# A change to a kernel

A Trainium2 kernel in Tile. Each change is traced through the code before it is run; then its result is given, and at the end why.

## The inputs

From the reference program:

~~~python
D_MODEL = 1024
BATCH = 1
SEQ = 256
DEPTH = 2
GRID_W = 64
CTX_LEN = 256
EPS = 1e-6
N_MOD = 9
MIX_W = D_MODEL
POOL_W = MIX_W // 4
GLA_W = MIX_W // 4
ATT_W = MIX_W // 4
FNET_W = MIX_W - POOL_W - GLA_W - ATT_W
POOL_WINDOWS = (2, 4, 8, 16)
POOL_GW = POOL_W // len(POOL_WINDOWS)
GLA_HEADS = 4
GLA_DV = GLA_W // GLA_HEADS
GLA_DK = GLA_DV // 2
GLA_RANK = 16
GLA_TAU = 16.0
GLA_CHUNK = 64
ATT_HD = 64
ATT_QH = ATT_W // ATT_HD
ATT_KVH = 2
ATT_GROUP = ATT_QH // ATT_KVH
ROPE_FREQS = ATT_HD // 4
ROPE_THETA = 10000.0
Q_BLOCK = 128
FNET_HEADS = 4
FNET_HD = FNET_W // FNET_HEADS
D_FF = 2816
PROJ_SIZES = (POOL_W,
              GLA_HEADS * GLA_DK, GLA_HEADS * GLA_DK, GLA_W, GLA_RANK, GLA_RANK, GLA_W,
              ATT_QH * ATT_HD, ATT_KVH * ATT_HD, ATT_KVH * ATT_HD,
              FNET_W)
D_IN = sum(PROJ_SIZES)
kernel_name = 'hybrid_parallel_group_diffusion_block'
_drawn_inputs = setup_inputs
def setup_inputs(seed: int = 0) -> dict:
    key = jax.random.key(seed)
    ks = jax.random.split(key, 24)
    f32 = jnp.float32
    L, D = DEPTH, D_MODEL
    def nrm(k, shape, s):
        return jax.random.normal(k, shape, f32) * s
    return {
        'x': nrm(ks[0], (BATCH, SEQ, D), 1.0),
        'c': nrm(ks[1], (BATCH, D), 1.0),
        'ctx': nrm(ks[2], (BATCH, CTX_LEN, D), 1.0),
        'c_ctx': nrm(ks[3], (D,), 1.0),
        'w_mod': nrm(ks[4], (L, D, N_MOD * D), 0.5 * D ** -0.5),
        'b_mod': nrm(ks[5], (L, N_MOD * D), 0.01),
        'norm_g': 1.0 + nrm(ks[6], (L, 3, D), 0.02),
        'ffn_wg': nrm(ks[7], (L, 2, D, D_FF), D ** -0.5),
        'ffn_wu': nrm(ks[8], (L, 2, D, D_FF), D ** -0.5),
        'ffn_wd': nrm(ks[9], (L, 2, D_FF, D), D_FF ** -0.5),
        'w_in': nrm(ks[10], (L, D, D_IN), D ** -0.5),
        'w_out': nrm(ks[11], (L, MIX_W, D), MIX_W ** -0.5),
        'pool_w': nrm(ks[12], (L, len(POOL_WINDOWS), POOL_GW, POOL_GW), POOL_GW ** -0.5),
        'pool_scale': 1.0 + nrm(ks[13], (L, POOL_W), 0.1),
        'gla_wa': nrm(ks[14], (L, 2, GLA_RANK, GLA_HEADS * GLA_DK), GLA_RANK ** -0.5),
        'gla_ba': nrm(ks[15], (L, 2, GLA_HEADS * GLA_DK), 0.1),
        'gla_norm': 1.0 + nrm(ks[16], (L, GLA_DV), 0.02),
        'att_qnorm': 1.0 + nrm(ks[17], (L, ATT_HD), 0.02),
        'att_knorm': 1.0 + nrm(ks[18], (L, ATT_HD), 0.02),
        'fnet_w': nrm(ks[19], (L, FNET_W, FNET_W), FNET_W ** -0.5),
        'final_norm': 1.0 + nrm(ks[20], (D,), 0.02),
    }
def setup_inputs(seed=0):
    import zlib
    import numpy as np
    out = dict(_drawn_inputs(seed))
    spreads = {}
    factors = {'b_mod': 4.073,
     'norm_g': 5.725,
     'pool_scale': 2.929,
     'gla_ba': 8.0,
     'gla_norm': 8.0,
     'att_qnorm': 8.0,
     'att_knorm': 8.0,
     'final_norm': 2.955}
    for name, (base, spread) in spreads.items():
        noise = np.random.default_rng([zlib.crc32(name.encode()), seed]).standard_normal(out[name].shape)
        drawn = base * np.exp(spread * noise) if base else spread * noise
        out[name] = __import__('jax').numpy.asarray(drawn.astype(out[name].dtype))
    for name, factor in factors.items():
        out[name] = (out[name] * factor).astype(out[name].dtype)
    return out
~~~

## The kernel

This version passes the check below. Parts that the changes do not touch are left out, as marked.

~~~python
from contextlib import ExitStack
import numpy as np
import concourse.bass as bass
import concourse.tile as tile
from concourse import mybir
from concourse._compat import with_exitstack
F32 = mybir.dt.float32
F32R = mybir.dt.float32r
U8 = mybir.dt.uint8
AF = mybir.ActivationFunctionType
ALU = mybir.AluOpType
AX = mybir.AxisListType
PSUM = bass.MemoryType.PSUM
P = 128
D = 1024
KB = D // P
NL = 256
T = 512
EPS = 1e-6
DFF = 2816
PARTS = ((0, 8), (8, 8), (16, 6))
LEVELS = (64, 32, 16, 8, 4, 2, 1)
CONST_COLS = (("trif", 128), ("trib", 128), ("strf", 128), ("strb", 128), ("hm", 256))
MIXC = sum(n for _, n in CONST_COLS)
# ... lines 25 to 49 left out
    sc = 1.0 / np.sqrt(256.0 * 64.0)
# ... lines 51 to 67 left out
    lm = np.zeros((P, len(LEVELS), P), np.float32)
# ... lines 69 to 73 left out
def backbone_kernel(ctx: ExitStack, tc: tile.TileContext, a: dict, out: bass.AP):
    nc = tc.nc
    V, A, TE, SY = nc.vector, nc.scalar, nc.tensor, nc.sync
    cpool = ctx.enter_context(tc.tile_pool(name="cpool", bufs=1))
    wpool = ctx.enter_context(tc.tile_pool(name="wpool", bufs=3))
    npool = ctx.enter_context(tc.tile_pool(name="npool", bufs=1))
    ps = ctx.enter_context(tc.tile_pool(name="ps", bufs=1, space=PSUM))
    uid = [0]
    def nm(s):
        uid[0] += 1
        return f"{s}_{uid[0]}"
    DENSE_BANKS = {"mm": (0, 1, 2), "pa": (3, 4), "sc": (5,), "pt": (6,), "aux": (7,)}
    MIXER_BANKS = {"mm": (0, 1), "pa": (2, 3), "sc": (4, 5), "pt": (6,), "aux": (7,)}
    banks = dict(DENSE_BANKS)
    taken = {}
    def bank(tag="mm", lab="b"):
        own = banks[tag]
        taken[tag] = taken.get(tag, -1) + 1
        return ps.tile([P, 512], F32, tag=f"bank{own[taken[tag] % len(own)]}", name=nm(lab), bufs=1)
    GQ = nc.gpsimd
    base = cpool.tile([P, 6 * P], F32, name="base")
# ... lines 95 to 98 left out
    mhalf = cpool.tile([P, 8], F32, name="mhalf")
    V.memset(mhalf, -0.5)
    oneb = cpool.tile([P, 1], F32, name="oneb")
    V.memset(oneb, 1.0)
    xT = cpool.tile([P, KB, T], F32, name="xT")
    modT = [cpool.tile([P, 9, KB, 2], F32, name=f"modT{l}") for l in range(2)]
    gsc = [cpool.tile([P, 3, KB, 2], F32, name=f"gsc{l}") for l in range(2)]
    gate = [cpool.tile([P, 2, KB, 2], F32, name=f"gate{l}") for l in range(2)]
    scc = cpool.tile([P, KB, 2], F32, name="scc")
    vt = [cpool.tile([P, P], F32, name=f"vt{i}") for i in range(2)]
    def conditioning(sp):
        crow = sp.tile([16, P], F32, name="crow")
        SY.dma_start(crow[0:8, :], a["c"].rearrange("o (r q) -> (o r) q", q=P))
        SY.dma_start(crow[8:16, :], a["c_ctx"].rearrange("(r q) -> r q", q=P))
        A.activation(scc[:, 0, 0:1], oneb, AF.Silu)
        pt = bank("aux", lab="pt")
        TE.transpose(pt[:, 0:16], crow, ident[0:16, 0:16])
        A.activation(scc, pt[:, 0:16].rearrange("p (v k) -> p k v", v=2), AF.Silu)
    def small_vectors(sp):
        vrow = [sp.tile([P, P], F32, name=f"vrow{l}") for l in range(2)]
# ... lines 119 to 131 left out
    def load_tokens(sp, tiles):
        n_ = 0
        ss = sp.tile([P, 4], F32, name="ss0")
        junk = sp.tile([P, D], F32, tag="mh", name="junk", bufs=3)
# ... lines 136 to 149 left out
    class First:
        def __init__(self, sp, raws):
            self.sp, self.raws = sp, raws
            self.cp = sp.tile([P, KB, P], F32R, name="cparts")
            V.memset(self.cp.bitcast(F32), 0.0)
            cv = self.cp[:, :, 0:4].rearrange("p k (v h) -> p k v h", h=2)
            A.copy(cv[:, :, :, 0], scc)
            V.tensor_tensor(cv[:, :, :, 1], scc, cv[:, :, :, 0].bitcast(F32), ALU.subtract)
        def load(self, kb):
            raw = self.raws[kb // 2 % 2][:, kb % 2]
            for m in range(2):
                SY.dma_start(raw[:, :, m * P:(m + 1) * P],
                             a["w_mod"][0, :, m * D + kb * P:m * D + (kb + 1) * P].rearrange("(k p) c -> p k c", p=P))
            return raw
        def make(self, kb, raw):
# ... lines 165 to 167 left out
            for q in range(2):
                hi = self.sp.tile([P, 4, 256], F32R, tag="mh", name=nm("mh"), bufs=3)
                lo = self.sp.tile([P, 4, 256], F32R, tag="ml", name=nm("ml"), bufs=3)
# ... lines 171 to 176 left out
            mrow = self.sp.tile([4, 256], F32, tag="mrow", name=nm("mrow"), bufs=2)
# ... lines 178 to 181 left out
            msum = self.sp.tile([P, 2, 2], F32, tag="msum", name=nm("msum"), bufs=2)
# ... lines 183 to 191 left out
    nx = {"raw": 2, "hi": 2}
    def pick(tag, nb, own):
        if own is None:
            turn[tag] += 1
            own = not xtra or turn[tag] % (nb + nx[tag]) < nb
        if own or not xtra:
            return dict(pool=wpool, tag=tag, bufs=nb)
        return dict(pool=xtra[-1], tag="x" + tag, bufs=nx[tag])
    def rawtile(own=None):
        k = pick("raw", 2, own)
        return k.pop("pool").tile([P, 8, 256], F32, name=nm("raw"), **k)
    def wload(src, n, own=None, pin=False):
        raw = rawtile(own)
        ins = SY.dma_start(raw[:, 0:n, 0:src.shape[1]], src.rearrange("(k p) c -> p k c", p=P))
        if pin:
            tc.keep_in_program_order(ins)
        return raw
    def wtiles(own=None):
        k = pick("hi", 3, own)
        pool, tag = k.pop("pool"), k.pop("tag")
        return (pool.tile([P, 8, P], F32R, tag=tag, name=nm("hi"), **k),
                pool.tile([P, 8, P], F32R, tag=tag + "l", name=nm("lo"), **k))
    def wsplit(raw, n, c0, own=None, pin=False):
        hi, lo = wtiles(own)
        i0 = A.copy(hi[:, 0:n, :], raw[:, 0:n, c0:c0 + P])
        i1 = V.tensor_tensor(lo[:, 0:n, :], raw[:, 0:n, c0:c0 + P], hi[:, 0:n, :].bitcast(F32), ALU.subtract)
        if pin:
            tc.keep_in_program_order(i0)
            tc.keep_in_program_order(i1)
        return hi, lo
    def ffn_raw(l, i, kind, f2, own=None, pin=False):
        w = a["ffn_wg" if kind == "g" else "ffn_wu"][l, i]
        return wload(w[:, f2 * 256:f2 * 256 + 256], KB, own, pin)
    def ffn_first(l, i):
        raws = {(k, 0): ffn_raw(l, i, k, 0, True) for k in ("g", "u")}
        return raws, {(k, f): wsplit(raws[k, 0], KB, f * P, True) for k, f in (("g", 0), ("u", 0), ("g", 1))}
    def mix_first(l):
        wi = a["w_in"][l]
        raw_r = wload(wi[:, 768:800], KB, True)
        raw_qk = wload(wi[:, 256:512], KB, True)
        rw = wtiles(True)[0]
        A.copy(rw[:, :, 0:32], raw_r[:, :, 0:32])
        V.tensor_tensor(rw[:, :, 32:64], raw_r[:, :, 0:32], rw[:, :, 0:32].bitcast(F32), ALU.subtract)
        return rw, [wsplit(raw_qk, KB, c, True) for c in (0, P)]
    def mm3(o, whl, ahl, kbs, n, tok0=0, first=True, last=True, k0=0):
        wh, wl = whl
        ah, al = ahl
        for q, kb in enumerate(kbs):
            st = first and q == 0
            sp_ = last and q == len(kbs) - 1
            mh = ah[:, k0 + kb, tok0:tok0 + n]
            TE.matmul(o, wh[:, kb, :], mh, start=st, stop=False)
            TE.matmul(o, wh[:, kb, :], al[:, k0 + kb, tok0:tok0 + n], start=False, stop=False)
            TE.matmul(o, wl[:, kb, :], mh, start=False, stop=sp_)
    def mod_finish(l, m0, m1, nv=2):
        for m in range(m0, m1):
            if m in (1, 4, 7):
                g = m // 3
                V.scalar_tensor_tensor(gsc[l][:, g, :, 0:nv], modT[l][:, m, :, 0:nv], 1.0,
                                       vt[l][:, 72 + 8 * g:80 + 8 * g, None].broadcast_to((P, KB, nv)),
                                       op0=ALU.add, op1=ALU.mult)
            if m in (2, 8):
                V.tensor_scalar_mul(gate[l][:, m // 6, :, 0:nv], modT[l][:, m, :, 0:nv], 0.5)
    class Mods:
        def __init__(self, pool, l, m0, m1):
            self.pool, self.l, self.m0, self.m1 = pool, l, m0, m1
            self.red = pool.tile([P, 9, 2, 32], F32, tag=f"red{m0}", name=nm("red"))
            self.steps = self._steps()
        def nvec(self, m):
            return 1 if self.l == 1 and m >= 5 else 2
        def _steps(self):
            l = self.l
            for m in range(self.m0, self.m1):
                nv = self.nvec(m)
                acc = [self.pool.tile([P, D], F32, tag=f"acc{v}", name=nm("acc")) for v in range(nv)]
                for kb in range(KB):
                    wm = self.pool.tile([P, D], F32, tag="wmb", name=nm("wmb"), bufs=2)
# ... lines 269 to 279 left out
                for v in range(nv):
                    tr = self.pool.tile([P, D], F32, tag="tr", name=nm("tr"))
# ... lines 282 to 298 left out
            yield
        def run(self, n=1):
            for _ in range(n):
                if next(self.steps, "end") == "end":
                    return False
            return True
    def rsqrt(out, ps, tmp, scale):
        n = out.shape[-1]
        V.tensor_scalar(tmp, ps, scale, EPS, op0=ALU.mult, op1=ALU.add)
        nc.gpsimd.tensor_tensor(out, tmp, mhalf[:, 0:n], ALU.pow)
    class Stats:
        def __init__(self, S):
            self.S, self.n = S, len(S) * NL
            self.acc = npool.tile([P, T], F32, tag="ssacc", name=nm("ssacc"))
            self.sq = None
            self.pb = {}
            self.rr = {}
        def add(self, kb, s=None):
# ... lines 317 to 320 left out
            if kb < KB - 1:
                sq = npool.tile([P, T], F32, tag="sq", name=nm("sq"))
# ... lines 323 to 325 left out
            if self.sq is None:
                self.sq = npool.tile([P, T], F32, tag="sqz", name=nm("sqz"))
            A.activation(self.sq[:, c], xT[:, kb, c], AF.Square)
        def fin(self, s, bc=True):
            pt = bank("sc", lab="ss")
            for k in range(2):
                c = slice((2 * s + k) * P, (2 * s + k + 1) * P)
                TE.matmul(pt[:, k:k + 1], self.acc[:, c], ones[:, 0:1], start=True, stop=False)
                TE.matmul(pt[:, k:k + 1], self.sq[:, c], ones[:, 0:1], start=False, stop=True)
            self.spread(s, pt[:, 0:2], bc)
        def spread(self, s, ss, bc=True, pb=None):
            ms = npool.tile([P, 2], F32, tag="ms", name=nm("ms"), bufs=2)
            rr = npool.tile([P, 2], F32, tag="rr", name=nm("rr"), bufs=2)
            rsqrt(rr, ss, ms, 1.0 / D)
            self.rr[s] = rr
            if not bc:
                return
            pb = bank(("pt", "aux")[s], lab="pb")[:, 0:NL] if pb is None else pb[:, s * NL:(s + 1) * NL]
            for k in range(2):
                TE.matmul(pb[:, k * P:(k + 1) * P], rr[:, k:k + 1].broadcast_to((P, P)), ident, start=True, stop=True)
            self.pb[s] = pb
    def adaln_kb(st, l, g, msh, xhl, s, kb):
        xh, xl = xhl
        c = slice(s * NL, (s + 1) * NL)
        tt = npool.tile([P, NL], F32, tag="tt", name=nm("tt"), bufs=3)
        V.scalar_tensor_tensor(tt, xT[:, kb, c], gsc[l][:, g, kb, s:s + 1], st.pb[s],
                               op0=ALU.mult, op1=ALU.mult)
        sh = modT[l][:, msh, kb, s:s + 1]
        A.activation(xh[:, kb, c], tt, AF.Identity, bias=sh)
        V.scalar_tensor_tensor(xl[:, kb, c], tt, sh, xh[:, kb, c].bitcast(F32), op0=ALU.add, op1=ALU.subtract)
    def xtiles():
        return tuple(npool.tile([P, KB, T], F32R, tag=x, name=nm(x)) for x in ("xh", "xl"))
    def adaln(st, l, g, msh):
        xhl = xtiles()
        for s in st.S:
            for kb in range(KB):
                adaln_kb(st, l, g, msh, xhl, s, kb)
        return xhl
    def residual(o, m, gt, s):
        c = slice(s * NL, (s + 1) * NL)
        V.scalar_tensor_tensor(xT[:, m, c], o[:, c], gt[:, m, s:s + 1], xT[:, m, c], op0=ALU.mult, op1=ALU.add)
    def down(m_raw, nk, order, yhl, gt, S, new, bg=(), nxt=None, done=lambda m: None):
        n = len(S) * NL
        for mp in range(0, KB, 2):
            last = mp == KB - 2 and new is not None
            rd = m_raw(mp, False if last else None)
            if not last:
                for j in range(2):
                    m = mp + j
                    po = bank(("mm", "pa")[j], lab="po")
                    mm3(po[:, 0:n], wsplit(rd, nk, j * P), yhl, order, n)
                    for s in S:
                        residual(po, m, gt, s)
                    if new is not None:
                        new.add(m)
                        done(m)
                    for f in bg:
                        f()
                continue
            ws = [wsplit(rd, nk, j * P, False) for j in range(2)]
            if nxt:
                ahead.append(nxt())
            pos = [bank(("mm", "pa")[j], lab="po") for j in range(2)]
            for s in S:
                for j in range(2):
                    mm3(pos[j][:, s * NL:(s + 1) * NL], ws[j], yhl, order, NL, tok0=s * NL)
                    residual(pos[j], mp + j, gt, s)
                    new.add(mp + j, s)
                    done(mp + j)
                new.fin(s, bc=new.bc)
    def group_kb(outs, ahl, kb, c, low=True):
        ah, al = ahl
        for o, (wh, wl) in outs:
            TE.matmul(o[:, c], wh[:, kb, :], ah[:, kb, c], start=(kb == 0), stop=False)
            TE.matmul(o[:, c], wh[:, kb, :], al[:, kb, c], start=False, stop=False)
            if low:
                TE.matmul(o[:, c], wl[:, kb, :], ah[:, kb, c], start=False, stop=(kb == KB - 1))
    def group(outs, ahl, S):
        for s in S:
            for kb in range(KB):
                group_kb(outs, ahl, kb, slice(s * NL, (s + 1) * NL))
    def half_ffn(l, i, S, st, mods_at=None, done=None, nxt=None):
# ... lines 408 to 411 left out
        with tc.tile_pool(name=nm("ffn"), bufs=2) as fp:
# ... lines 413 to 415 left out
            if ahead:
                raws, first3 = ahead.pop()
            def chunk(kind, f, own=None):
                if (kind, f) in early:
                    return early.pop((kind, f))
                key = kind, f // 2
                if key not in raws:
                    raws[key] = ffn_raw(l, i, kind, f // 2, own)
                return wsplit(raws[key], KB, (f % 2) * P, own, pin=own is False or boot and f < 2)
            def pbank(kind):
                return bank("mm" if kind == "g" else "pa", lab="p" + kind)
            def hidden():
                return (fp.tile([P, 8, T], F32R, tag="hh", name=nm("hh"), bufs=1),
                        fp.tile([P, 8, T], F32R, tag="hl", name=nm("hl"), bufs=1))
            if st is None:
                big = [fp.tile([P, 4 * D], F32, tag=x, name=nm("big"), bufs=1) for x in ("hh", "hl")]
                with tc.tile_pool(name="start", bufs=1) as sp:
# ... lines 433 to 480 left out
            mp_ = tc.tile_pool(name=nm("mods"), bufs=1)
            bga, bgb, flush = mods_at(mp_.__enter__()) if mods_at else ((), (), lambda: None)
            for f0, nf in PARTS:
                hh, hl = hidden()
                for j in range(nf):
# ... lines 486 to 493 left out
                    sg = fp.tile([P, T], F32, tag="sg", name=nm("sg"))
                    hf = fp.tile([P, T], F32, tag="hf", name=nm("hf"))
# ... lines 496 to 501 left out
                if f0 + nf == DFF // P:
                    new = Stats(S)
                    new.bc = done is None
                    flush()
                def rdn(mp, own):
                    return wload(a["ffn_wd"][l, i][f0 * P:(f0 + nf) * P, mp * P:(mp + 2) * P], nf, own)
                down(rdn, nf, range(nf), (hh, hl), gate[l][:, i], S, new, bgb, nxt, done or (lambda m: None))
# ... lines 509 to 512 left out
    def mixer(l, st):
        co = l == 0
        NQ = T if co else NL
        S = (0, 1) if co else (0,)
        TL = (0, 1, 2, 3) if co else (0, 1)
        NT = len(TL)
        xhl = xh, xl = adaln(st, l, 1, 3)
        wi = a["w_in"][l]
        ms = ExitStack()
        def pool_(name):
            return ms.enter_context(tc.tile_pool(name=nm(name), bufs=1))
        fp, pp, ap_, gp = pool_("fnet"), pool_("pool"), pool_("att"), pool_("gp")
        mix = gp.tile([P, MIXC], F32, name=nm("mix"))
# ... lines 526 to 530 left out
        lm = gp.tile([P, len(LEVELS) * P], U8, name=nm("lm"))
        lf = gp.tile([P, 2, T], F32, tag="E", name=nm("lf"), bufs=2)
# ... lines 533 to 535 left out
        rows = gp.tile([P, 3, 64], F32, name=nm("rows"))
        for k, nme in enumerate(("gla_norm", "att_qnorm", "att_knorm")):
            SY.dma_start(rows[:, k, :], a[nme][l][None, :].broadcast_to((P, 64)))
        rT = gp.tile([65, T], F32, tag="E", name=nm("rT"), bufs=2)
        waug = gp.tile([65, 256], F32, name=nm("waug"))
# ... lines 541 to 545 left out
        SY.dma_start(waug[64:65, :], a["gla_ba"][l:l + 1].rearrange("o d c -> o (d c)"))
        def proj_fm(raw, c0, dst_cb, n=T):
            o = bank(lab="pfm")
            mm3(o[:, 0:n], wsplit(raw, KB, c0), xhl, range(KB), n)
            dst_cb(o)
        def proj_tm(raw, dst_cb, tiles):
            ws = []
            for j in range(2):
                hi, lo = wtiles()
                hi = hi.rearrange("p k c -> p (k c)").rearrange("p (k c) -> p k c", c=256)
                lo = lo.rearrange("p k c -> p (k c)").rearrange("p (k c) -> p k c", c=256)
                A.copy(hi, raw[:, 4 * j:4 * j + 4, :])
                V.tensor_tensor(lo, raw[:, 4 * j:4 * j + 4, :], hi.bitcast(F32), ALU.subtract)
                ws.append((hi, lo))
            for t in tiles:
                o = bank(lab="ptm")
                oo = o[:, 0:256]
                ts = slice(t * P, (t + 1) * P)
                for kb in range(KB):
                    wh, wl = ws[kb // 4]
                    k = kb % 4
                    TE.matmul(oo, xh[:, kb, ts], wh[:, k, :], start=(kb == 0), stop=False)
                    TE.matmul(oo, xh[:, kb, ts], wl[:, k, :], start=False, stop=False)
                    TE.matmul(oo, xl[:, kb, ts], wh[:, k, :], start=False, stop=(kb == KB - 1))
                dst_cb(t, o)
                yield
        qk = gp.tile([P, 2, T], F32, name=nm("qk"))
        q_, k_ = qk[:, 0], qk[:, 1]
# ... lines 574 to 586 left out
        A.mul(q_[:, 0:NQ], pre[0][0][:, 0:NQ], 32.0 ** -0.5)
        A.copy(k_, pre[1][0])
        gt = []
        for t2 in range(2):
            pz = bank("pa", lab="pz")
            for k in range(2):
                t = 2 * t2 + k
                TE.matmul(pz[:, k * 256:k * 256 + 256], rT[:, t * P:(t + 1) * P], waug, start=True, stop=True)
            e = gp.tile([P, 2, 256], F32, tag="AT", name=nm("e"), bufs=4)
            ef = e.rearrange("p t c -> p (t c)")
# ... lines 597 to 599 left out
            V.scalar_tensor_tensor(ef, pz, 0.0, ef, op0=ALU.min, op1=ALU.subtract)
            gt.append(e)
        def gtile(t, d):
            return gt[t // 2][:, t % 2, d * P:(d + 1) * P]
        bfb = gp.tile([P, 2, T], F32, name=nm("bfb"))
# ... lines 605 to 610 left out
        dec = gp.tile([P, 2, 4], F32, name=nm("dec"))
# ... lines 612 to 616 left out
        ktm = gp.tile([P, 4, P], F32, tag="og", name=nm("ktm"))
        A.copy(ktm.rearrange("p t c -> p (t c)"), pk)
        ORD = ((2, 3, 0), (3, 2, 1))
        Sst = [[None] * 3 for _ in range(2)]
        kxs = []
        for d in range(2):
# ... lines 623 to 626 left out
            kx = gp.tile([P, 3, P], F32, tag="kx", name=nm("kx"), bufs=2)
# ... lines 628 to 631 left out
        v_ = gp.tile([P, 4, 256], F32, name=nm("v"))
        def states(d):
            for k, t in enumerate(ORD[d]):
                pu = bank(lab="pus")
                TE.matmul(pu[:, 0:256], kxs[d][:, k], v_[:, t, :], start=True, stop=True)
                sn = gp.tile([P, 256], F32, tag=f"S{d}{k}", name=nm("S"))
                V.tensor_tensor(sn, pu[:, 0:256], cm["hm"], ALU.mult)
                if k:
                    V.scalar_tensor_tensor(sn, Sst[d][k - 1], dec[:, d, t:t + 1], sn, op0=ALU.mult, op1=ALU.add)
                Sst[d][k] = sn
        rope = ap_.tile([P, 2, 2, 64], F32, name=nm("rope"))
        SY.dma_start(rope.rearrange("p a t d -> p (a t d)"), a["k_rope"])
        vK = ap_.tile([P, 4, P], F32, name=nm("vK"))
        xqk = ap_.tile([P, 4, 6, 64], F32, name=nm("xqk"))
        qkT = ap_.tile([P, 3, T], F32, name=nm("qkT"))
        msq = ap_.tile([P, 4, 2, 6], F32, name=nm("msq"))
        def prep(t, o, h0, nh):
            x = xqk[:, t, h0:h0 + nh]
            ov = o[:, 0:nh * 64].rearrange("p (h d) -> p h d", d=64)
            sq = ap_.tile([P, 4, 64], F32, tag="t1", name=nm("sq"), bufs=2)[:, 0:nh]
            if h0 == 0:
                A.copy(x.rearrange("p (b g) d -> p g b d", b=2), ov.rearrange("p (g b) d -> p g b d", b=2))
            else:
                A.copy(x, ov)
            A.activation(sq, x, AF.Square)
            m0, m1 = msq[:, t, 0, h0:h0 + nh], msq[:, t, 1, h0:h0 + nh]
            V.tensor_reduce(m0, sq, axis=AX.X, op=ALU.add)
            rsqrt(m1, m0, m0, 1.0 / 64)
            V.tensor_tensor(x, x, m1[:, :, None].broadcast_to((P, nh, 64)), ALU.mult)
            gr = rows[:, 1 if h0 == 0 else 2, None, :].broadcast_to((P, nh, 64))
            V.tensor_tensor(x, x, gr, ALU.mult)
            if t < 2:
                t1 = ap_.tile([P, 4, 64], F32, tag="t1", name=nm("t1"), bufs=2)[:, 0:nh]
                tv = t1.rearrange("p h (x f d) -> p h x f d", x=2, f=2)
                xv = x.rearrange("p h (x f d) -> p h x f d", x=2, f=2)
                sv = rope[:, 1, t].rearrange("p (x f d) -> p x f d", x=2, f=2)
                for f in range(2):
                    V.tensor_tensor(tv[:, :, :, f], xv[:, :, :, 1 - f],
                                    sv[:, None, :, f].broadcast_to((P, nh, 2, 16)), ALU.mult)
                V.tensor_tensor(x, x, rope[:, 0, t, None, :].broadcast_to((P, nh, 64)), ALU.mult)
                V.tensor_tensor(x, x, t1, ALU.add)
            nb = nh // 2
            pt = bank("pt", lab="ptq")
            for b in range(nb):
                TE.transpose(pt[:, b * P:(b + 1) * P],
                             x[:, 2 * b:2 * b + 2].rearrange("p h d -> p (h d)"), ident)
            A.copy(qkT[:, h0 // 2:h0 // 2 + nb, t * P:(t + 1) * P],
                   pt[:, 0:nb * P].rearrange("p (b q) -> p b q", q=P))
        def kv_cb(t, o):
            prep(t, o, 4, 2)
            A.copy(vK[:, t, :], o[:, P:256])
        AT = {}
        def scores(kt, qt, merge):
            for h0 in (0, 2):
                pas = [bank("pa", lab="pa") for _ in range(2)]
                for t in TL:
                    c = slice(t * P, (t + 1) * P)
                    for h, pa in enumerate(pas, h0):
                        hp = slice(32 * h, 32 * h + 32)
                        TE.matmul(pa[:, c], kt[hp, c], qt[hp, c], start=True, stop=True, tile_position=(32 * h, 0))
                for h, pa in enumerate(pas, h0):
                    merge(h, pa)
                yield
        def level_operands(li):
            s = LEVELS[li]
            E = gp.tile([P, 2, T], F32, tag="E", name=nm("E"), bufs=2)
            qt, kt = E[:, 0], E[:, 1]
            def vw(x):
                return x[:, 0:NQ].rearrange("p (b h s) -> p b h s", h=2, s=s)
            nb = NQ // (2 * s)
            F, B, Q, K = vw(bf), vw(bb), vw(qt), vw(kt)
            fm = F[:, :, 0, s - 1:s].broadcast_to((P, nb, s))
            bm = B[:, :, 1, 0:1].broadcast_to((P, nb, s))
            V.tensor_tensor(Q[:, :, 1], F[:, :, 1], fm, ALU.subtract)
            V.tensor_tensor(Q[:, :, 0], B[:, :, 0], bm, ALU.subtract)
            if s > 1:
                V.tensor_tensor(K[:, :, 0], fm, F[:, :, 0], ALU.subtract)
                V.tensor_tensor(K[:, :, 1], bm, B[:, :, 1], ALU.subtract)
                A.activation(E[:, :, 0:NQ], E[:, :, 0:NQ], AF.Exp, scale=1.0 / 16)
                V.tensor_tensor(E[:, :, 0:NQ], E[:, :, 0:NQ], qk[:, :, 0:NQ], ALU.mult)
            else:
                A.activation(qt[:, 0:NQ], qt[:, 0:NQ], AF.Exp, scale=1.0 / 16)
                V.tensor_tensor(qt[:, 0:NQ], qt[:, 0:NQ], q_[:, 0:NQ], ALU.mult)
                kt = k_
            return kt, qt
        def levels():
            for h in range(4):
                AT[h] = gp.tile([P, 4, P], F32, tag="AT", name=nm("AT"), bufs=4)
            ops = level_operands(0)
            yield from scores(k_, q_, lambda h, pa: A.mul(AT[h][:, 0:NT].rearrange("p t q -> p (t q)"), pa[:, 0:NQ], 2.0))
            for li in range(len(LEVELS)):
                kt, qt = ops
                if li + 1 < len(LEVELS):
                    ops = level_operands(li + 1)
                mk = lm[:, li * P:(li + 1) * P][:, None, :].broadcast_to((P, NT, P))
                yield from scores(kt, qt, lambda h, pa, mk=mk: V.copy_predicated(
                    AT[h][:, 0:NT], mk, pa[:, 0:NQ].rearrange("p (t q) -> p t q", q=P)))
            yield from outputs()
        prev = {0: ((0, 1), (1, 2)), 1: ((0, 2), (1, 1)), 2: ((1, 0),), 3: ((0, 0),)}
        mg = gp.tile([P, 4, 2, 4], F32, name=nm("mg"))
        def outputs():
            qe = gp.tile([P, 2, T], F32, tag="E", name=nm("qe"), bufs=2)
            A.activation(qe[:, :, 0:NQ], bfb[:, :, 0:NQ], AF.Exp, scale=1.0 / 16)
            for d in range(2):
                V.tensor_tensor(qe[:, d, 0:NQ], qe[:, d, 0:NQ], q_[:, 0:NQ], ALU.mult)
            og = og_[0]
            for t in TL:
                c = slice(t * P, (t + 1) * P)
                po = bank("pa", lab="pog")
                for k, (d, si) in enumerate(prev[t]):
                    TE.matmul(po[:, 0:256], qe[:, d, c], Sst[d][si], start=(k == 0), stop=False)
                for h in range(4):
                    TE.matmul(po[:, h * 64:h * 64 + 64], AT[h][:, t, :], v_[:, t, h * 64:(h + 1) * 64],
                              start=False, stop=(h == 3))
                pov = po[:, 0:256].rearrange("p (h d) -> p h d", d=64)
                if t % 2:
                    sq = ap_.tile([P, 4, 64], F32, tag="t1", name=nm("sq"), bufs=2)
                else:
                    sq = gp.tile([P, 4, 64], F32, tag="kx", name=nm("sq"), bufs=2)
                A.activation(sq, pov, AF.Square)
                V.tensor_reduce(mg[:, t, 0], sq, axis=AX.X, op=ALU.add)
                rsqrt(mg[:, t, 1], mg[:, t, 0], mg[:, t, 0], 1.0 / 64)
                V.tensor_tensor(sq, pov, mg[:, t, 1, :, None].broadcast_to((P, 4, 64)), ALU.mult)
                V.tensor_tensor(sq, sq, og[:, t].rearrange("p (h d) -> p h d", d=64), ALU.mult)
                to_fm(sq.rearrange("p h d -> p (h d)"), 2, t)
                yield
        yatt = xqk[:, :, 0:4].rearrange("p t h d -> p t (h d)")
        def softmax(sc, nn):
            mx = ap_.tile([P, 4], F32, tag="mx", name=nm("mx"), bufs=4)
            V.tensor_reduce(mx[:, 0:1], sc[:, 0:nn], axis=AX.X, op=ALU.max)
            V.tensor_scalar_mul(mx[:, 1:2], mx[:, 0:1], -0.125)
            pr = ap_.tile([P, T], F32, tag="pr", name=nm("pr"), bufs=2)
            A.activation(pr[:, 0:nn], sc[:, 0:nn], AF.Exp, bias=mx[:, 1:2], scale=0.125, accum_out=mx[:, 2:3])
            V.reciprocal(mx[:, 3:4], mx[:, 2:3])
            V.tensor_scalar_mul(pr[:, 0:nn], pr[:, 0:nn], mx[:, 3:4])
            return pr
        def tile_heads(t):
            k0, nk = (0, 4) if t < 2 else (2, 2)
            nn = nk * P
            pTs = {}
            for b in range(2):
                scs = [bank("sc", lab="sc") for _ in range(2)]
                for g in range(2):
                    hp = slice(64 * g, 64 * g + 64)
                    TE.matmul(scs[g][:, 0:nn], qkT[hp, b, t * P:(t + 1) * P], qkT[hp, 2, k0 * P:T],
                              start=True, stop=True, tile_position=(64 * g, 0))
                prs = [softmax(scs[g], nn) for g in range(2)]
                for g in range(2):
                    pt = bank("pt", lab="pt")
                    for k in range(nk):
                        TE.transpose(pt[:, k * P:(k + 1) * P], prs[g][:, k * P:(k + 1) * P], ident)
                    pT = pTs[g, b] = ap_.tile([P, T], F32, tag="pT", name=nm("pT"), bufs=4)
                    A.copy(pT[:, 0:nn], pt[:, 0:nn])
                yield
            pv = bank("aux", lab="pv")
            for g in range(2):
                for k in range(nk):
                    for b in range(2):
                        TE.matmul(pv[64 * b:64 * b + 64, g * P:(g + 1) * P], vK[:, k0 + k, 64 * g:64 * g + 64],
                                  pTs[g, b][:, k * P:(k + 1) * P], start=(k == 0), stop=(k == nk - 1),
                                  tile_position=(0, 64 * b))
            A.copy(yatt[:, t], pv[:, 0:256])
        def y_heads(t):
            yh, yl = ysplit_tiles()
            c = slice(t * P, (t + 1) * P)
            src = yatt[:, t].rearrange("p (g q) -> p g q", g=2)
            A.copy(yh[:, 4:6, c], src)
            V.tensor_tensor(yl[:, 4:6, c], src, yh[:, 4:6, c].bitcast(F32), ALU.subtract)
        def run(g):
            for _ in g:
                pass
        def drive(*streams):
            st_ = [[0, n, g] for g, n in streams]
            while st_:
                e = min(st_, key=lambda e: (e[0] + 0.5) / e[1])
                e[0] += 1
                if next(e[2], "end") == "end":
                    st_.remove(e)
        banks.update(MIXER_BANKS)
        run(proj_tm(wload(wi[:, 1312:1568], KB), kv_cb, range(4)))
        run(proj_tm(wload(wi[:, 1056:1312], KB), lambda t, o: prep(t, o, 0, 4), TL))
        later = []
        def att_units():
            for t in TL:
                yield from tile_heads(t)
                if yhl:
                    while later:
                        y_heads(later.pop(0))
                later.append(t)
                yield
        PADW = 272
        up = pp.tile([P, 2, 2, PADW], F32, name=nm("up"))
        u_ = fp.tile([P, 4, 256], F32, name=nm("u"))
        og_ = []
        def dense():
            yield from proj_tm(wload(wi[:, 512:768], KB), lambda t, o: A.copy(v_[:, t, :], o[:, 0:256]), range(4))
            for d in range(2):
                states(d)
                yield
            og = gp.tile([P, 4, 256], F32, tag="og", name=nm("og"))
            og_.append(og)
            yield from proj_tm(wload(wi[:, 800:1056], KB), lambda t, o: A.activation(og[:, t, :], o[:, 0:256], AF.Silu), TL)
            V.tensor_tensor(og[:, 0:NT].rearrange("p t (h d) -> p (t h) d", d=64),
                            og[:, 0:NT].rearrange("p t (h d) -> p (t h) d", d=64),
                            rows[:, 0, None, :].broadcast_to((P, 4 * NT, 64)), ALU.mult)
            yield from proj_tm(wload(wi[:, 1568:1824], KB), lambda t, o: A.copy(u_[:, t, :], o[:, 0:256]), TL)
            V.memset(up.rearrange("p a b c -> p (a b) c")[:, :, 0:8], 0.0)
            V.memset(up.rearrange("p a b c -> p (a b) c")[:, :, 264:272], 0.0)
            raw = wload(wi[:, 0:256], KB)
            for j in range(2):
                proj_fm(raw, j * P, lambda o, j=j: A.copy(up[:, j, 0:len(S), 8:264],
                                                          o[:, 0:NQ].rearrange("p (s c) -> p s c", c=NL)), n=NQ)
                yield
            yield from fnet()
            yield from pool()
        yhl = []
        def ysplit_tiles():
            if not yhl:
                yhl.extend(npool.tile([P, KB, T], F32R, tag=x, name=nm("y")) for x in ("xh", "xl"))
            return yhl
        def to_fm(src, blk0, t):
            yh, yl = ysplit_tiles()
            turn["y"] += 1
            pt = bank(("aux", "sc", "pt")[turn["y"] % 3], lab="pty")
            c = slice(t * P, (t + 1) * P)
            for j in range(2):
                TE.transpose(pt[:, j * P:(j + 1) * P], src[:, j * P:(j + 1) * P], ident)
            pv = pt[:, 0:256].rearrange("p (j q) -> p j q", j=2)
            A.copy(yh[:, blk0:blk0 + 2, c], pv)
            V.tensor_tensor(yl[:, blk0:blk0 + 2, c], pv, yh[:, blk0:blk0 + 2, c].bitcast(F32), ALU.subtract)
        def ysplit(blk, src, c=slice(0, NQ)):
            yh, yl = ysplit_tiles()
            A.copy(yh[:, blk, c], src)
            V.tensor_tensor(yl[:, blk, c], src, yh[:, blk, c].bitcast(F32), ALU.subtract)
        def pool():
            inv = pp.tile([P, 2, NL], F32, name=nm("inv"))
            SY.dma_start(inv.rearrange("p a c -> p (a c)"), a["k_inv"])
            pw = pp.tile([P, 2, P], F32, name=nm("pw"))
            V.memset(pw, 0.0)
            for g in range(4):
                hf = slice(64 * (g % 2), 64 * (g % 2) + 64)
                SY.dma_start(pw[hf, g // 2, hf], a["pool_w"][l, g])
            Z = slice(0, len(S))
            lo_, hi_, al_ = slice(0, 64), slice(64, P), slice(0, P)
            for j in range(2):
                sa = pp.tile([P, 2, PADW], F32, tag="sa", name=nm("sa"))
                sb = pp.tile([P, 2, PADW], F32, tag="sb", name=nm("sb"))
                def addsh(o, i, pr, r0, r1, d0, d1):
                    V.tensor_tensor(o[pr, Z, r0:r1], i[pr, Z, r0 + d0:r1 + d0], i[pr, Z, r0 + d1:r1 + d1], ALU.add)
                addsh(sa, up[:, j], al_, 1, 272, -1, 0)
                if j == 0:
                    addsh(sb, sa, hi_, 2, 271, -1, 1)
                else:
                    addsh(sb, sa, al_, 2, 271, -1, 1)
                    addsh(sa, sb, al_, 4, 269, -2, 2)
                    addsh(sb, sa, hi_, 8, 264, -4, 4)
                ml = pp.tile([P, 2, NL], F32, tag="ml", name=nm("ml"))
                iv = inv[:, j, None, :].broadcast_to((P, len(S), NL))
                for pr, src in ((lo_, sa), (hi_, sb)):
                    V.tensor_tensor(ml[pr, Z], src[pr, Z, 8:264], iv[pr], ALU.mult)
                V.tensor_tensor(ml[:, Z], ml[:, Z], up[:, j, Z, 8:264], ALU.subtract)
                py = bank(lab="pyp")
                TE.matmul(py[:, 0:NQ], pw[:, j, :], ml[:, Z].rearrange("p s c -> p (s c)"), start=True, stop=True)
                scl = vt[1][:, 96 + 2 * l + j:97 + 2 * l + j]
                yh, yl = yhl
                A.mul(yh[:, j, 0:NQ], py[:, 0:NQ], scl)
                V.scalar_tensor_tensor(yl[:, j, 0:NQ], py[:, 0:NQ], scl, yh[:, j, 0:NQ].bitcast(F32),
                                       op0=ALU.mult, op1=ALU.subtract)
                yield
        def fnet():
            dn = fp.tile([P, 2, 256], F32, name=nm("dn"))
            SY.dma_start(dn.rearrange("p t c -> p (t c)"), a["k_dft"][:, 0:512])
            df = fp.tile([P, 2, 512], F32, tag="ab", name=nm("df"))
            dd = df[:, 0, 0:256].rearrange("p (z c) -> p z c", z=2)
            fw = df[:, 1].rearrange("p (k c) -> p k c", k=2)
            SY.dma_start(df[:, 0, 0:256], a["k_dft"][:, 512:768])
            SY.dma_start(fw, a["fnet_w"][l].rearrange("(k p) c -> p k c", p=P))
            wz = fp.tile([P, 2, 2, 256], F32, name=nm("wz"))
            for z in range(2):
                pw_ = bank(lab="pwz")
                for k in range(2):
                    TE.matmul(pw_[:, k * 256:(k + 1) * 256], dd[:, z, :], fw[:, k, :], start=True, stop=True)
                A.copy(wz[:, z].rearrange("p k c -> p (k c)"), pw_)
            yield
            ab = fp.tile([P, 2, 2, 256], F32, tag="ab", name=nm("ab"))
            for s in S:
                pa = bank(lab="pab")
                for fb in range(2):
                    for t in range(2):
                        TE.matmul(pa[:, fb * 256:(fb + 1) * 256], u_[:, 2 * s + t, fb * P:(fb + 1) * P], dn[:, t, :],
                                  start=(t == 0), stop=(t == 1))
                A.copy(ab[:, s].rearrange("p f c -> p (f c)"), pa)
                yield
                for m in range(2):
                    py = bank(lab="pyf")
                    for z, c in ((0, slice(0, 129)), (1, slice(129, 256))):
                        for fb in range(2):
                            TE.matmul(py[:, c], wz[:, z, fb, m * P:(m + 1) * P], ab[:, s, fb, c],
                                      start=(fb == 0), stop=(fb == 1))
                    both = pp.tile([P, 2, PADW], F32, tag=("sa", "sb")[m], name=nm("yy"))
                    yy, y2 = both[:, 0, 0:NL], both[:, 1, 0:127]
                    A.copy(y2, py[:, 129:256])
                    A.copy(yy[:, 0:129:128], py[:, 0:129:128])
                    V.tensor_tensor(yy[:, 1:128], py[:, 1:128], y2, ALU.add)
                    V.tensor_tensor(yy[:, 255:128:-1], py[:, 1:128], y2, ALU.subtract)
                    ysplit(6 + m, yy, slice(s * NL, (s + 1) * NL))
                    yield
        steps = 4 + 2 + 2 * NT + 2 + 1 + 3 * len(S) + 2
        drive((levels(), 16 + NT), (att_units(), 3 * NT), (dense(), steps))
        yh, yl = yhl
        for t in later:
            y_heads(t)
        banks.update(DENSE_BANKS)
        ms.close()
        new = Stats(S)
        new.bc = True
        with tc.tile_pool(name=nm("wout"), bufs=1) as xp:
            xtra.append(xp)
            turn.update(hi=-1)
            down(lambda mp, own: wload(a["w_out"][l][:, mp * P:(mp + 2) * P], KB, mp < 4), KB, (0, 1, 6, 7, 4, 5, 2, 3),
                 (yh, yl), modT[l][:, 5], S, new, nxt=lambda: ffn_first(l, 1))
            xtra.pop()
        return new
    def background(ra, rb, *jobs):
        def at(pool):
            q = [Mods(pool, *j) for j in jobs]
            def f(n):
                acc = [0.0]
                def g():
                    acc[0] += n
                    while acc[0] >= 1:
                        acc[0] -= 1
                        while q and not q[0].run():
                            q.pop(0)
                return g
            return [f(ra)], [f(rb)], f(1000)
# ... lines 968 to 990 left out
    with tc.tile_pool(name="fin", bufs=1) as fp:
        for hf in range(2):
            for t in range(2):
                o = fp.tile([P, 512], F32, name=nm("o"))
# ... lines 995 to 999 left out
_INS = ['x', 'c', 'ctx', 'c_ctx', 'w_mod', 'b_mod', 'norm_g', 'ffn_wg', 'ffn_wu', 'ffn_wd', 'w_in', 'w_out',
        'pool_w', 'pool_scale', 'gla_wa', 'gla_ba', 'gla_norm', 'att_qnorm', 'att_knorm', 'fnet_w', 'final_norm']
_OUTS = [((1, 256, 1024), 'float32')]
def kernel(**inputs):
# ... lines 1004 to 1009 left out
    for name, v in feed.items():
        arrays[f"in_{name}_dram"] = v
        args[name] = nc.dram_tensor(f"in_{name}_dram", v.shape, mybir.dt.from_np(v.dtype), kind="ExternalInput").ap()
    outs = [nc.dram_tensor(f"out_{i}_dram", shape, mybir.dt.from_np(np.dtype(dt)), kind="ExternalOutput").ap()
# ... lines 1014 to 1019 left out
~~~

## The check

Each version is built for the chip and then run in the instruction-level simulator with its race detector on. The run must end, and the outputs must be finite and agree with the reference within bounds. A version can fail by a data race, a semaphore race, a deadlock, NaN or inf, wrong values, a read of memory that it has not written, or a refusal by the build. The simulator fills memory that was never written with NaN and refuses most reads of bytes that still belong to an earlier tile. Tile gives a tile its slot at its first write; tiles of one tag take their slots in the order in which the code first writes them, while other ready work may be reordered; a deadlock over slots is found when the kernel is built.

## Change 1, to the kernel above

~~~diff
--- before.py
+++ after.py
@@ -82,7 +82,7 @@
     def nm(s):
         uid[0] += 1
         return f"{s}_{uid[0]}"
-    DENSE_BANKS = {"mm": (0, 1, 2), "pa": (3, 4), "sc": (5,), "pt": (6,), "aux": (7,)}
+    DENSE_BANKS = {"mm": (4, 0, 1), "pa": (5, 2), "sc": (3,), "pt": (6,), "aux": (7,)}
     MIXER_BANKS = {"mm": (0, 1), "pa": (2, 3), "sc": (4, 5), "pt": (6,), "aux": (7,)}
     banks = dict(DENSE_BANKS)
     taken = {}
@@ -592,7 +592,7 @@
             for k in range(2):
                 t = 2 * t2 + k
                 TE.matmul(pz[:, k * 256:k * 256 + 256], rT[:, t * P:(t + 1) * P], waug, start=True, stop=True)
-            e = gp.tile([P, 2, 256], F32, tag="AT", name=nm("e"), bufs=4)
+            e = gp.tile([P, 2, 4, P], F32, tag="AT", name=nm("e"), bufs=2)[:, 0].rearrange("p (t c) q -> p t (c q)", t=2)
             ef = e.rearrange("p t c -> p (t c)")
             A.activation(ef, pz, AF.Abs)
             A.activation(ef, ef, AF.Exp, scale=-1.0)
@@ -682,15 +682,24 @@
             A.copy(vK[:, t, :], o[:, P:256])
         AT = {}
         def scores(kt, qt, merge):
-            for h0 in (0, 2):
+            nf = 4 // NT
+            for h0 in range(0, 4, 2 * nf):
                 pas = [bank("pa", lab="pa") for _ in range(2)]
-                for t in TL:
-                    c = slice(t * P, (t + 1) * P)
-                    for h, pa in enumerate(pas, h0):
-                        hp = slice(32 * h, 32 * h + 32)
-                        TE.matmul(pa[:, c], kt[hp, c], qt[hp, c], start=True, stop=True, tile_position=(32 * h, 0))
-                for h, pa in enumerate(pas, h0):
-                    merge(h, pa)
+                first = True
+                for f in range(nf):
+                    for t in TL:
+                        c = slice(t * P, (t + 1) * P)
+                        o = slice(f * NQ + t * P, f * NQ + (t + 1) * P)
+                        for b in (1, 0):
+                            h = h0 + 2 * f + b
+                            hp = slice(32 * h, 32 * h + 32)
+                            ins = TE.matmul(pas[b][:, o], kt[hp, c], qt[hp, c], start=True, stop=True,
+                                            tile_position=(32 * h, 0))
+                            if not first:
+                                tc.keep_in_program_order(ins)
+                            first = False
+                for b in range(2):
+                    merge(AT[b][:, h0 // 2:h0 // 2 + nf, 0:NT], pas[b].rearrange("p (f t q) -> p f t q", f=nf, q=P))
                 yield
         def level_operands(li):
             s = LEVELS[li]
@@ -715,18 +724,16 @@
                 kt = k_
             return kt, qt
         def levels():
-            for h in range(4):
-                AT[h] = gp.tile([P, 4, P], F32, tag="AT", name=nm("AT"), bufs=4)
+            for b in range(2):
+                AT[b] = gp.tile([P, 2, 4, P], F32, tag="AT", name=nm("AT"), bufs=2)
             ops = level_operands(0)
-            yield from scores(k_, q_, lambda h, pa: A.mul(AT[h][:, 0:NT].rearrange("p t q -> p (t q)"), pa[:, 0:NQ], 2.0))
+            yield from scores(k_, q_, lambda o, pa: A.mul(o, pa, 2.0))
             for li in range(len(LEVELS)):
                 kt, qt = ops
                 if li + 1 < len(LEVELS):
                     ops = level_operands(li + 1)
-                mk = lm[:, li * P:(li + 1) * P][:, None, :].broadcast_to((P, NT, P))
-                yield from scores(kt, qt, lambda h, pa, mk=mk: V.copy_predicated(
-                    AT[h][:, 0:NT], mk, pa[:, 0:NQ].rearrange("p (t q) -> p t q", q=P)))
-            yield from outputs()
+                mk = lm[:, li * P:(li + 1) * P][:, None, None, :].broadcast_to((P, 4 // NT, NT, P))
+                yield from scores(kt, qt, lambda o, pa, mk=mk: V.copy_predicated(o, mk, pa))
         prev = {0: ((0, 1), (1, 2)), 1: ((0, 2), (1, 1)), 2: ((1, 0),), 3: ((0, 0),)}
         mg = gp.tile([P, 4, 2, 4], F32, name=nm("mg"))
         def outputs():
@@ -741,7 +748,7 @@
                 for k, (d, si) in enumerate(prev[t]):
                     TE.matmul(po[:, 0:256], qe[:, d, c], Sst[d][si], start=(k == 0), stop=False)
                 for h in range(4):
-                    TE.matmul(po[:, h * 64:h * 64 + 64], AT[h][:, t, :], v_[:, t, h * 64:(h + 1) * 64],
+                    TE.matmul(po[:, h * 64:h * 64 + 64], AT[h % 2][:, h // 2, t, :], v_[:, t, h * 64:(h + 1) * 64],
                               start=False, stop=(h == 3))
                 pov = po[:, 0:256].rearrange("p (h d) -> p h d", d=64)
                 if t % 2:
@@ -771,10 +778,12 @@
             pTs = {}
             for b in range(2):
                 scs = [bank("sc", lab="sc") for _ in range(2)]
-                for g in range(2):
+                for g in (1, 0):
                     hp = slice(64 * g, 64 * g + 64)
-                    TE.matmul(scs[g][:, 0:nn], qkT[hp, b, t * P:(t + 1) * P], qkT[hp, 2, k0 * P:T],
-                              start=True, stop=True, tile_position=(64 * g, 0))
+                    ins = TE.matmul(scs[g][:, 0:nn], qkT[hp, b, t * P:(t + 1) * P], qkT[hp, 2, k0 * P:T],
+                                    start=True, stop=True, tile_position=(64 * g, 0))
+                    if not g:
+                        tc.keep_in_program_order(ins)
                 prs = [softmax(scs[g], nn) for g in range(2)]
                 for g in range(2):
                     pt = bank("pt", lab="pt")
@@ -784,12 +793,16 @@
                     A.copy(pT[:, 0:nn], pt[:, 0:nn])
                 yield
             pv = bank("aux", lab="pv")
-            for g in range(2):
+            first = True
+            for g in (1, 0):
                 for k in range(nk):
-                    for b in range(2):
-                        TE.matmul(pv[64 * b:64 * b + 64, g * P:(g + 1) * P], vK[:, k0 + k, 64 * g:64 * g + 64],
-                                  pTs[g, b][:, k * P:(k + 1) * P], start=(k == 0), stop=(k == nk - 1),
-                                  tile_position=(0, 64 * b))
+                    for b in (1, 0):
+                        ins = TE.matmul(pv[64 * b:64 * b + 64, g * P:(g + 1) * P], vK[:, k0 + k, 64 * g:64 * g + 64],
+                                        pTs[g, b][:, k * P:(k + 1) * P], start=(k == 0), stop=(k == nk - 1),
+                                        tile_position=(0, 64 * b))
+                        if not first:
+                            tc.keep_in_program_order(ins)
+                        first = False
             A.copy(yatt[:, t], pv[:, 0:256])
         def y_heads(t):
             yh, yl = ysplit_tiles()
@@ -807,24 +820,27 @@
                 e[0] += 1
                 if next(e[2], "end") == "end":
                     st_.remove(e)
-        banks.update(MIXER_BANKS)
-        run(proj_tm(wload(wi[:, 1312:1568], KB), kv_cb, range(4)))
-        run(proj_tm(wload(wi[:, 1056:1312], KB), lambda t, o: prep(t, o, 0, 4), TL))
-        later = []
         def att_units():
+            for _ in range(3 * NT // 2):
+                yield
             for t in TL:
                 yield from tile_heads(t)
-                if yhl:
-                    while later:
-                        y_heads(later.pop(0))
-                later.append(t)
                 yield
         PADW = 272
         up = pp.tile([P, 2, 2, PADW], F32, name=nm("up"))
         u_ = fp.tile([P, 4, 256], F32, name=nm("u"))
         og_ = []
         def dense():
+            yield from proj_tm(wload(wi[:, 1312:1568], KB), kv_cb, range(4))
+            yield from proj_tm(wload(wi[:, 1056:1312], KB), lambda t, o: prep(t, o, 0, 4), TL)
             yield from proj_tm(wload(wi[:, 512:768], KB), lambda t, o: A.copy(v_[:, t, :], o[:, 0:256]), range(4))
+            V.memset(up.rearrange("p a b c -> p (a b) c")[:, :, 0:8], 0.0)
+            V.memset(up.rearrange("p a b c -> p (a b) c")[:, :, 264:272], 0.0)
+            raw = wload(wi[:, 0:256], KB)
+            for j in range(2):
+                proj_fm(raw, j * P, lambda o, j=j: A.copy(up[:, j, 0:len(S), 8:264],
+                                                          o[:, 0:NQ].rearrange("p (s c) -> p s c", c=NL)), n=NQ)
+                yield
             for d in range(2):
                 states(d)
                 yield
@@ -835,15 +851,6 @@
                             og[:, 0:NT].rearrange("p t (h d) -> p (t h) d", d=64),
                             rows[:, 0, None, :].broadcast_to((P, 4 * NT, 64)), ALU.mult)
             yield from proj_tm(wload(wi[:, 1568:1824], KB), lambda t, o: A.copy(u_[:, t, :], o[:, 0:256]), TL)
-            V.memset(up.rearrange("p a b c -> p (a b) c")[:, :, 0:8], 0.0)
-            V.memset(up.rearrange("p a b c -> p (a b) c")[:, :, 264:272], 0.0)
-            raw = wload(wi[:, 0:256], KB)
-            for j in range(2):
-                proj_fm(raw, j * P, lambda o, j=j: A.copy(up[:, j, 0:len(S), 8:264],
-                                                          o[:, 0:NQ].rearrange("p (s c) -> p s c", c=NL)), n=NQ)
-                yield
-            yield from fnet()
-            yield from pool()
         yhl = []
         def ysplit_tiles():
             if not yhl:
@@ -936,19 +943,25 @@
                     V.tensor_tensor(yy[:, 255:128:-1], py[:, 1:128], y2, ALU.subtract)
                     ysplit(6 + m, yy, slice(s * NL, (s + 1) * NL))
                     yield
-        steps = 4 + 2 + 2 * NT + 2 + 1 + 3 * len(S) + 2
-        drive((levels(), 16 + NT), (att_units(), 3 * NT), (dense(), steps))
+        banks.update(MIXER_BANKS)
+        fz = fnet()
+        drive((levels(), 8 * max(1, NT // 2)), (att_units(), 9 * NT // 2), (dense(), 12 + 3 * NT))
+        next(fz)
+        ysplit_tiles()
+        for t in TL:
+            y_heads(t)
+        run(pool())
+        drive((outputs(), NT), (fz, 3 * len(S) + 1))
         yh, yl = yhl
-        for t in later:
-            y_heads(t)
         banks.update(DENSE_BANKS)
+        taken.clear()
         ms.close()
         new = Stats(S)
         new.bc = True
         with tc.tile_pool(name=nm("wout"), bufs=1) as xp:
             xtra.append(xp)
             turn.update(hi=-1)
-            down(lambda mp, own: wload(a["w_out"][l][:, mp * P:(mp + 2) * P], KB, mp < 4), KB, (0, 1, 6, 7, 4, 5, 2, 3),
+            down(lambda mp, own: wload(a["w_out"][l][:, mp * P:(mp + 2) * P], KB, mp < 4), KB, (4, 5, 0, 1, 2, 3, 6, 7),
                  (yh, yl), modT[l][:, 5], S, new, nxt=lambda: ffn_first(l, 1))
             xtra.pop()
         return new
~~~

### Trace

1. The hunks, in order.
- `DENSE_BANKS`: mm (4,0,1), pa (5,2), sc (3).
- `e`: tag "AT", shape [P,2,4,128], bufs 2, viewed as [P,2,256].
- `scores`: `nf` head pairs share a "pa" bank pair; pinned matmul order.
- `levels`: two AT tiles of [P,2,4,128]; 4-D mask; `outputs()` removed from it.
- `outputs`: reads `AT[h % 2][:, h // 2, t, :]`.
- `tile_heads`: g and b reversed, pins; banks "sc", "aux".
- `att_units`: `3 * NT // 2` empty yields, no `y_heads`.
- `dense`: takes the kv and q projections; pool projection moved up; `fnet`, `pool` removed.
- Tail: new `drive` counts, `next(fz)`, `y_heads`, `pool`, second `drive`, `taken.clear()`, new `down` order.

2. Tag "AT". Before 4 × 2 KiB, now 2 × 4 KiB: 8 KiB either way. `[:, 0]` is [P,4,128], contiguous, regrouped to [P,2,256], so `ef` is 512 wide like `pz`. The two `e` tiles hold both slots. `AT[0]` and `AT[1]` need them released. The readers through `gtile` are partly left out, but they lie above `levels`, so they are traced earlier and depend on nothing from AT.

3. `scores`, NT=4: nf=1, h0 = 0, 2; o = c; heads h0+1 then h0. The merge target is `AT[b][:, h0//2:h0//2+1, 0:4]`, so head h sits at `AT[h%2][:, h//2]`, which `outputs` reads. Two yields per call, 8 calls, 16 = `8 * 2`.
NT=2: nf=2, NQ=256, h0 = 0 only. f=0 writes columns 0..255 with heads 0, 1; f=1 writes 256..511 with heads 2, 3. The view is f=2, t=2, q=128, matching `AT[b][:, 0:2, 0:2]`. `mk` is (P,2,2,128): three free dims, as `prep` uses on VectorE. Indices agree.

4. Do two row tiles now write one bank? For NT=4 each `pas[b]` has a single `tile_position`. For NT=2 `pas[1]` is written by head 1 at `(32, 0)` and then by head 3 at `(96, 0)`; `pas[0]` by `(0, 0)` and `(64, 0)`. Each output covers all 128 partitions, since `kt[hp, c]` has 128 columns, so all four quadrants of the bank. The issue order is:
- f0 t0: h1→pas1, h0→pas0
- f0 t1: h1→pas1, h0→pas0
- f1 t0: h3→pas1, h2→pas0

The h3 matmul follows the last h1 matmul into `pas[1]` with one matmul between. The Trainium skill, "TensorE: Matmul & The Clock Gate", states that matmuls in different row groups run concurrently, starting about 4 ns apart; they start and end in program order, which does not mean one ends before the next starts. The Trainium skill, "PSUM — Partial Sum Buffer", states that different row tiles may not access one bank at the same time, that software must synchronise them, and that disjoint columns still collide. `tc.keep_in_program_order(ins)` fixes queue order only. Within one tile, Tile gives two TensorE instructions queue order and no semaphore. The h3 matmul waits only for the slot of `pas[1]` and for `kt`, `qt`, all already met by h1. No line orders h1's completion before h3's write. This is a PSUM bank conflict in layer 1, first at `scores(k_, q_, ...)`.

5. Trace order of `drive`, NT=4. Keys are (i+0.5)/n with n = 16, 18, 24. `dense` steps: kv at i=0..3, q at i=4..7, v 8..11, pool projection 12..13, `states` 14..15, og 16..19, u 20..23: 24 = 12+12. `att_units` has 6 empty yields; i=6 (key 0.361) runs `tile_heads(0)`, b=0. `dense` steps with key below 0.361: i+0.5 < 8.67, i ≤ 8. So all of `qkT` and `vK` are written by then.

6. NT=2: n = 8, 9, 18. kv at i=0..3, q at i=4, 5 (key 0.306). `att_units` has 3 empty yields; i=3 has key 0.389, after `dense` i ≤ 6. `qkT[:, 2]` for tiles 0..3, `qkT[:, 0:2]` for tiles 0, 1 and `vK` are written first. The trailing `og` multiply runs at the start of the u step, and all streams run to their end before the tail.

7. `yatt` overlays `xqk[:, :, 0:4]`. It is written after every q `prep` has been traced, so the transposes that read `x` come first, and Tile orders the overwrite after them. `y_heads(t)` reads it after the first `drive`.

8. Tag "E", bufs 2. `rT` and `lf` are earlier tenants; `level_operands(0)` is traced earlier than before relative to the projections, but still after their printed readers. Level li+1 takes the slot of level li−1, whose readers are already traced. `qe` follows the last level. No cycle forms.

9. Tags "xh", "xl", bufs 1. `yh` and `yl` take the slots of `xhl`. The first write is now in `y_heads`, after the last `proj_tm` of `dense`, so the release precedes it. Blocks written: 4:6 `y_heads`, 0..1 `pool`, 2:4 `to_fm`, 6..7 `fnet`. `down`'s order (4,5,0,1,2,3,6,7) is a permutation of all eight.

10. Tags "sa", "sb", "ab", "og", "kx". `pool()` now runs wholly before the `yy` tiles of `fnet`; each tile's readers are traced before the next tile's first write. `next(fz)` finishes the reads of `df` before `ab` is written. `og` takes `ktm`'s slot as before. `fz` has 3 yields per stream and one ending call, `3 * len(S) + 1`. `sq` on "kx" follows `states`.

11. `pv` loop. For g=1, k=0: b=1 starts on partitions 64..127, b=0 on 0..63, different quadrants, so the zero regions are independent. g=1 finishes all k before g=0 issues `start=True`, which clears bits and keeps data; the pins hold that order. These are column tiles, which may share a bank. `scs[0]` and `scs[1]` are separate banks 4 and 5.

12. `DENSE_BANKS` still assigns eight distinct banks. At mixer entry `st.pb` lives in 6 and 7, unchanged. `taken.clear()` restarts the rotation at banks 4 and 5; these are slot tags with bufs 1, so `down` waits for the last tenants' release. The use of banks in `half_ffn` is partly left out.

13. Weighing. Layer 0 traces clean: the riskiest early read, `tile_heads(0)` on `qkT`, is closed by the empty yields. No deadlock, unwritten read or index error was found. One fault stands: in layer 1 `pas[b]` is written from two row tiles with queue order only, on every schedule. The pins may be all the check requires, or the build may refuse the pairing. The forecast is a failure by PSUM bank conflict.

Verdict before the run: it fails with a data race (chance of passing: 36 in 100).

### Result

The version failed with a data race.

~~~text
PsumBankConflict: PSUM bank conflict (core 0): PE WRITE(pa_1683_10796) and the earlier PE WRITE(pa_1683_10796) both use PSUM bank 5, partitions 0-31, and nothing orders them: the earlier instruction is PE instruction #6683 and engine PE is only synchronized with PE instructions through #6672. PSUM collision: two Tensor Engine matmuls from different row tiles (stationary operands at SBUF partitions 32 and 96, tiling mode 32x128) write the same PSUM bank quadrant (partitions 0-127 and 0-127) without ordering. The PE array runs different row tiles of one tiling mode concurrently; on trn2 this is NRT error 1004 (PSUM_COLLISION) at 4 or more fp32 columns per matmul and silently wrong sums at 1-2 columns.
Prior Instruction I-10799 :  PE Matmult out=[dt.float32@pa_1683_10796_set+128:[[512, 128], [1, 128]]] in=[dt.float32@qk_1643_10556_set+32896:[[1024, 32], [1, 128]], dt.float32@qk_1643_10556_set+33408:[[1024, 32], [1, 128]]] start_tensor_calc=True stop_tensor_calc=True tile_size=(32, 128) tile_position=(32, 0) 
Current Instruction I-10801 :  PE Matmult out=[dt.float32@pa_1683_10796_set+256:[[512, 128], [1, 128]]] in=[dt.float32@qk_1643_10556_set+98304:[[1024, 32], [1, 128]], dt.float32@qk_1643_10556_set+98816:[[1024, 32], [1, 128]]] start_tensor_calc=True stop_tensor_calc=True tile_size=(32, 128) tile_position=(96, 0) 
~~~

## Trying a fix

Step 4 found it: I-10799 is head 1 at `(32, 0)`, writing column 128; I-10801 is head 3 at `(96, 0)`, writing column 256 of the same `pa_1683_10796`, unordered. A repair needs one row tile per bank tile: fresh banks for each `f`.

~~~diff
--- before.py
+++ after.py
@@ -685,20 +685,19 @@
             nf = 4 // NT
             for h0 in range(0, 4, 2 * nf):
-                pas = [bank("pa", lab="pa") for _ in range(2)]
-                first = True
                 for f in range(nf):
+                    pas = [bank("pa", lab="pa") for _ in range(2)]
+                    first = True
                     for t in TL:
                         c = slice(t * P, (t + 1) * P)
-                        o = slice(f * NQ + t * P, f * NQ + (t + 1) * P)
                         for b in (1, 0):
                             h = h0 + 2 * f + b
                             hp = slice(32 * h, 32 * h + 32)
-                            ins = TE.matmul(pas[b][:, o], kt[hp, c], qt[hp, c], start=True, stop=True,
+                            ins = TE.matmul(pas[b][:, c], kt[hp, c], qt[hp, c], start=True, stop=True,
                                             tile_position=(32 * h, 0))
                             if not first:
                                 tc.keep_in_program_order(ins)
                             first = False
-                for b in range(2):
-                    merge(AT[b][:, h0 // 2:h0 // 2 + nf, 0:NT], pas[b].rearrange("p (f t q) -> p f t q", f=nf, q=P))
+                    for b in range(2):
+                        merge(AT[b][:, h0 // 2 + f, 0:NT], pas[b][:, 0:NQ].rearrange("p (t q) -> p t q", q=P))
                 yield
         def level_operands(li):
@@ -733,5 +732,5 @@
                 if li + 1 < len(LEVELS):
                     ops = level_operands(li + 1)
-                mk = lm[:, li * P:(li + 1) * P][:, None, None, :].broadcast_to((P, 4 // NT, NT, P))
+                mk = lm[:, li * P:(li + 1) * P][:, None, :].broadcast_to((P, NT, P))
                 yield from scores(kt, qt, lambda o, pa, mk=mk: V.copy_predicated(o, mk, pa))
         prev = {0: ((0, 1), (1, 2)), 1: ((0, 2), (1, 1)), 2: ((1, 0),), 3: ((0, 0),)}
~~~

Each bank tile now takes one head, and head 3's tile waits for the release of head 1's, after its merge on another engine. Output, mask and source of a merge all have shape (P, NT, P), and the yields per call stay as `drive` counts them. Layer 1 gains merges and slot waits, but no wait points forward. The remaining risk is a later fault in layer 1 that the first stop hid; layer 0's clean run makes it small. Chance of passing: 87 in 100.

The patched version passed the check.

The run confirms that one row tile per bank tile is enough for the check (the patched version was not run on a chip). It is not the only repair, as "needs" above has it: a wait on completion between the two heads' writes to one bank would also meet the rule. The patch cures the fault, and mends heads 0 and 2 in `pas[0]` as well. It gives up, in layer 1, the 512-column merge: each `scores` call now makes four merges of 256 columns, and the second pair of heads waits for the first pair's banks. The `AT` layout and the yields stay. The pins stay too, but for one: `first = True` now stands inside the loop over `f`, so in layer 1 the first matmul of the second pair (head 3) is no longer pinned.

## Why change 1 failed

The rule comes from the Trainium skill, "PSUM — Partial Sum Buffer": different row tiles may not access one bank at the same time, and software must synchronise them. With 128 fp32 columns per matmul, a chip raises error 1004 when the writes overlap (not run on a chip).

Before the change, each trip of `for h0 in (0, 2)` took fresh `pas` tiles, one head each, and a slot passed on only after `merge` had read it.

The trace in hindsight. Step 4 decided it: the hand-run order put "h3→pas1" two instructions after the last "h1→pas1", with `qk` operands as in `scores(k_, q_, ...)`. The result settles both doubts of step 13: pins are not enough, and the build accepts the pairing. Steps 2, 8 and 12 rested on left-out lines (readers of `gtile`, `lf`; banks in `half_ffn`). The message names bank 5, while `MIXER_BANKS` gives `pas[1]` the tag "bank2" or "bank3", whichever the count in `taken` selects; no step gave a bank number for `pas[1]`, and the mapping from tags to banks is not printed. The bank numbers in steps 11 and 12 are therefore to be read as those of the tags, not as the banks that the message counts. The same pairing on `pas[0]` (heads 0 and 2) goes unreported and is absent from the patched version.

To carry over. When a change packs several small-K matmul outputs into one PSUM tile, list the `tile_position` row of every writer of that tile for each value of the loop sizes. Two different row tiles of one tiling mode that write the same quadrant of one bank need a wait on completion between them, which program order on TensorE does not give; outputs in separate banks need none.
